# A change to a kernel

A Trainium2 kernel in Tile for eight cores. Each change is traced through the code before it is run; then its result is given, and at the end why.

## The inputs

From the reference program:

~~~python
D_MODEL = 1024
BATCH = 1
SEQ = 256
DEPTH = 4
GRID_W = 64
CTX_LEN = 256
N_MIXERS = 3
N_ATTN_LAYERS = (DEPTH + 2) // N_MIXERS
N_POOL_LAYERS = (DEPTH + 1) // N_MIXERS
N_RET_LAYERS = DEPTH // N_MIXERS
ATTN_HEADS = 16
ATTN_KV_HEADS = 4
ATTN_GROUP = ATTN_HEADS // ATTN_KV_HEADS
HEAD_DIM = D_MODEL // ATTN_HEADS
WINDOW = 128
ATTN_BLOCK = 128
ROPE_BASE = 10000.0
NEG_INF = -1e30
POOL_WINDOWS = (2, 4, 8, 16)
POOL_GROUPS = len(POOL_WINDOWS)
POOL_GROUP_DIM = D_MODEL // POOL_GROUPS
RET_HEADS = 4
RET_DK = D_MODEL // RET_HEADS
RET_DV = 2 * RET_DK
RET_CHUNK = 128
RET_BWD_OFFSET = 0.5
FFN_HIDDEN = ((8 * D_MODEL + 3 * 256 - 1) // (3 * 256)) * 256
NORM_EPS = 1e-6
kernel_name = 'hybrid_interleaved_dit_block'
_drawn_inputs = setup_float32
def setup_float32(seed: int = 0) -> dict:
    key = jax.random.key(0)
    ks = jax.random.split(key, 20)
    def nrm(k, shape, scale):
        return jax.random.normal(k, shape, jnp.float32) * scale
    qkv_cols = (ATTN_HEADS + 2 * ATTN_KV_HEADS) * HEAD_DIM
    ret_cols = 2 * RET_HEADS * RET_DK + 3 * RET_HEADS * RET_DV
    return {
        'x': nrm(ks[0], (BATCH, SEQ, D_MODEL), 1.0),
        'c': nrm(ks[1], (BATCH, D_MODEL), 1.0),
        'ctx': nrm(ks[2], (BATCH, CTX_LEN, D_MODEL), 1.0),
        'c_ctx': nrm(ks[3], (D_MODEL,), 1.0),
        'ada_w': nrm(ks[4], (DEPTH, D_MODEL, 6 * D_MODEL), 0.5 * D_MODEL ** -0.5),
        'ada_b': nrm(ks[5], (DEPTH, 6 * D_MODEL), 0.02),
        'norm_mix': 1.0 + nrm(ks[6], (DEPTH, D_MODEL), 0.1),
        'norm_ffn': 1.0 + nrm(ks[7], (DEPTH, D_MODEL), 0.1),
        'attn_w_qkv': nrm(ks[8], (N_ATTN_LAYERS, D_MODEL, qkv_cols), D_MODEL ** -0.5),
        'attn_w_o': nrm(ks[9], (N_ATTN_LAYERS, ATTN_HEADS * HEAD_DIM, D_MODEL), (ATTN_HEADS * HEAD_DIM) ** -0.5),
        'attn_q_norm': 1.0 + nrm(ks[10], (N_ATTN_LAYERS, HEAD_DIM), 0.1),
        'attn_k_norm': 1.0 + nrm(ks[11], (N_ATTN_LAYERS, HEAD_DIM), 0.1),
        'attn_sink': nrm(ks[12], (N_ATTN_LAYERS, ATTN_HEADS), 1.0),
        'pool_w': nrm(ks[13], (N_POOL_LAYERS, POOL_GROUPS, POOL_GROUP_DIM, POOL_GROUP_DIM), POOL_GROUP_DIM ** -0.5),
        'pool_scale': 1.0 + nrm(ks[14], (N_POOL_LAYERS, D_MODEL), 0.1),
        'ret_w_in': nrm(ks[15], (N_RET_LAYERS, D_MODEL, ret_cols), D_MODEL ** -0.5),
        'ret_w_o': nrm(ks[16], (N_RET_LAYERS, RET_HEADS * RET_DV, D_MODEL), (RET_HEADS * RET_DV) ** -0.5),
        'ffn_w_gate': nrm(ks[17], (DEPTH, D_MODEL, FFN_HIDDEN), D_MODEL ** -0.5),
        'ffn_w_up': nrm(ks[18], (DEPTH, D_MODEL, FFN_HIDDEN), D_MODEL ** -0.5),
        'ffn_w_down': nrm(ks[19], (DEPTH, FFN_HIDDEN, D_MODEL), FFN_HIDDEN ** -0.5),
    }
def setup_float32(seed=0):
    import zlib
    import numpy as np
    out = dict(_drawn_inputs(seed))
    spreads = {}
    factors = {'attn_q_norm': 8.0, 'attn_k_norm': 8.0, 'attn_sink': 8.0}
    for name, (base, spread) in spreads.items():
        noise = np.random.default_rng([zlib.crc32(name.encode()), seed]).standard_normal(out[name].shape)
        drawn = base * np.exp(spread * noise) if base else spread * noise
        out[name] = jnp.asarray(drawn.astype(out[name].dtype))
    for name, factor in factors.items():
        out[name] = (out[name] * factor).astype(out[name].dtype)
    return out
def setup_inputs():
    return {k: jnp.asarray(v).astype(jnp.bfloat16) for k, v in setup_float32(0).items()}
~~~

## The kernel

This version passes the check below. Parts that the changes do not touch are left out, as marked.

~~~python
import math
import numpy as np
import ml_dtypes
import concourse.bass as bass
import concourse.tile as tile
from concourse import mybir
BF = mybir.dt.bfloat16
F32 = mybir.dt.float32
I32 = mybir.dt.int32
AF = mybir.ActivationFunctionType
ALU = mybir.AluOpType
AX = mybir.AxisListType
ALL = [list(range(8))]
CORES = ("core_a", "core_b", "hbm")
LAT, CTX = 0, 1
# ... lines 16 to 22 stand in the diff
        "x": (None, CORES, None),
        "ctx": (None, CORES, None),
        "ada_w": (None, None, CORES),
# ... lines 26 to 34 left out
def _tables():
    bf = ml_dtypes.bfloat16
    t = {}
    ident = np.eye(128, dtype=np.float32)
# ... lines 39 to 52 left out
    for h in range(4):
# ... lines 54 to 59 left out
        bc = np.exp((256 - d) * lb)
# ... lines 61 to 77 left out
def kernel(tc, ins, outs):
# ... lines 79 to 83 left out
    with contextlib.ExitStack() as st:
        W = st.enter_context(tc.sbuf_pool(name="weights", bufs=1))
# ... lines 86 to 94 stand in the diff
        queue = []
        def pump(budget, after=None):
            while queue and budget > 0:
                size, issue = queue.pop(0)
                budget -= size
                d = issue()
                if after is not None:
                    tc.add_manual_dep(
                        d.ins,
                        after.ins.name,
                        mybir.DependencyInfo(mybir.DependencyClass.Sync, mybir.DependencyReason.DATA),
                        reason="pace weight loads",
                    )
        def pump_until(key):
            while key not in loaded:
                assert queue
                queue.pop(0)[1]()
        loaded = set()
        def load(size, out, in_, done=None):
# ... lines 114 to 124 left out
        ident = cb[:, 0:128]
        nc.scalar.dma_start(out=rows1[16:40, :], in_=ins["ada_b"][:, :].rearrange("l (m f) -> (l m) f", f=128))
        lazy = {}
        def tile_of(key, make):
            def get():
                if key not in lazy:
                    lazy[key] = make()
                return lazy[key]
# ... lines 133 to 144 stand in the diff
        tokx = SC.tile([64, 1024], BF, name="tokx", tag="scr")
        nc.scalar.dma_start(out=tokx[0:32, :], in_=ins["x"][0])
        nc.scalar.dma_start(out=tokx[32:64, :], in_=ins["ctx"][0])
# ... lines 148 to 151 left out
        wqkv, wo, g3raw, sink = {}, {}, {}, {}
        def load_attn(a):
            wqkv[a] = W.tile([128, 8, 256], BF, name=f"wqkv{a}")
            src = ins["attn_w_qkv"]
            g3raw[a] = W.tile([128, 2, 64], BF, name=f"g3raw{a}")
# ... lines 157 to 166 left out
            wo[a] = W.tile([128, 1024], BF, name=f"wo{a}")
            load(262144, lambda: wo[a][:], ins["attn_w_o"][a], ("attn", a))
        wg, wu, wd = {}, {}, {}
        def load_ffn(l):
            wg[l] = tile_of(("wg", l), lambda: W.tile([128, 8, HID], BF, name=f"wg{l}", tag=f"wg{l % 2}"))
# ... lines 172 to 182 stand in the diff
                    2048 * n,
                    lambda c=c, n=n: wd[l]()[0:n, c, :],
                    ins["ffn_w_down"][l, o : o + n, :],
                    ("ffn", l) if c == 2 else None,
# ... lines 187 to 205 left out
        wr = W.tile([128, 8, 1280], BF, name="wr", tag="wr")
# ... lines 207 to 227 left out
        wro = W.tile([128, 2, 1024], BF, name="wro")
# ... lines 229 to 234 left out
        nc.vector.memset(ones[:], 1.0)
        def bc(ap, n):
# ... lines 237 to 254 stand in the diff
            if flip[0]:
                if scale is None:
                    nc.scalar.copy(out, in_)
# ... lines 258 to 264 left out
        def gather(dst, src):
            sem = cc.sems[next(turn)]
            inc = cc.remote_dma_broadcast_einops(dst, src, remote_sem=sem, repeat="R p f -> S p R f")
            cc.wait_inc(sem, inc, acquire=[dst])
        def alltoall(dst, src):
            sem = cc.sems[next(turn)]
            inc = cc.remote_dma_broadcast_einops(dst, src, remote_sem=sem, rearrange="R p S f -> S p R f")
            cc.wait_inc(sem, inc, acquire=[dst])
        hbuf = [A1.tile([128, 8, 512], BF, name=f"h{s}") for s in range(2)]
        rbuf = [A1.tile([128, 8, 256], BF, name=f"rv{s}") for s in range(2)]
        hpbuf = [A1.tile([128, 8, 64], BF, name=f"hpr{s}") for s in range(2)]
        yrbuf = [A1.tile([128, 8, 32], BF, name=f"yr{s}") for s in range(2)]
        srbuf = [A1.tile([128, 8, 4], F32, name=f"sr{s}") for s in range(2)]
# ... lines 278 to 283 stand in the diff
        nc.vector.tensor_copy(cols1[:], tp1[:, 0:40])
        th0 = W.tile([128, 16], F32, name="th0")
        nc.scalar.activation(th0[:], cols1[:, 0:16], AF.Tanh, scale=0.5)
# ... lines 287 to 293 stand in the diff
            nc.tensor.transpose(tpx[:, 64 * k : 64 * k + 64], tokx[:, 128 * k : 128 * k + 128], ident[0:64, 0:64])
        for s in range(2):
            t = W.tile([128, 8, 32], F32, name=f"xr{s}")
            nc.vector.tensor_copy(t[:], tpx[:, 0:512].rearrange("p (k s t) -> p s k t", k=8, s=2)[:, s])
            xr.append(t)
        tp2 = PT.tile([128, 1024], BF, name="tp")
# ... lines 300 to 302 left out
        ada, amod = {}, {}
        def conditioning(l):
            pump_until(("ada", l))
            ps = PS.tile([128, 512], F32, name="sm")
            v = ps[:, 0:12].rearrange("p (m s) -> p m s", s=2)
# ... lines 308 to 314 stand in the diff
                snd[:].rearrange("p (m s) -> p m s", s=2), v, bc(cols1[:, 16 + 6 * l : 22 + 6 * l], 2), ALU.add
            )
            a = adabuf[l]
            gather(a[:], snd[:])
            ada[l] = a[:].rearrange("p r (m s) -> p (r m) s", s=2)
            am = W.tile([128, 2, 8, 2], F32, name=f"amod{l}")
            for w, part in ((0, 1), (1, 4)):
                nc.vector.scalar_tensor_tensor(
                    am[:, w],
                    ada[l][:, 8 * part : 8 * part + 8, :],
                    1.0,
                    bc(gains[:, 32 * w + 8 * l : 32 * w + 8 * l + 8], 2),
                    ALU.add,
                    ALU.mult,
                )
            amod[l] = am
# ... lines 331 to 349 stand in the diff
            if split:
                hf = SC.tile([128, 8, 32], F32, name="hf", tag="scr")
                nc.vector.tensor_tensor(hf[:], xn[:], sh, ALU.add)
                nc.scalar.copy(hv[:, 0], hf[:])
                nc.vector.tensor_tensor(hv[:, 1], hf[:], hv[:, 0], ALU.subtract)
            else:
                nc.vector.tensor_tensor(hv[:, 0], xn[:], sh, ALU.add)
# ... lines 357 to 375 stand in the diff
                            start=c == 0,
                            stop=c == n - 1,
                        )
                for i in range(2):
                    m = 2 * mp + i
                    evac(
                        yv[:, :, m, :],
# ... lines 383 to 417 stand in the diff
                for j in range(3):
                    nc.gpsimd.tensor_tensor(C[:, b, j, :], rope[:, 0, b, :], g3[:, j, :], ALU.mult)
                    nc.gpsimd.tensor_tensor(S[:, b, j, 0:32], rope[:, 1, b, 0:32], g3[:, j, 32:64], ALU.mult)
                    nc.gpsimd.tensor_tensor(S[:, b, j, 32:64], rope[:, 1, b, 32:64], g3[:, j, 0:32], ALU.mult)
            snk = W.tile([128, 2], F32, name=f"snk{a}")
# ... lines 423 to 445 stand in the diff
            sq = SC.tile([128, 2, 3, 64], F32, name="qsq", tag="scr")
            nc.scalar.activation(sq[:, :, j0:3, :], src, AF.Square)
            ms = A2.tile([128, 2, 3], F32, name="qms")
# ... lines 449 to 453 left out
            xn = SC.tile([128, 2, 3, 64], F32, name="qxn", tag="scr")
            nc.vector.tensor_tensor(xn[:, :, j0:3], src, bc(rs[:, :, j0:3], 64), ALU.mult)
            qf = SC.tile([128, 2, 3, 64], F32, name="qf", tag="scr")
# ... lines 457 to 460 left out
            else:
                t1 = SC.tile([128, 2, 3, 64], F32, name="qt1", tag="scr")
                t2 = SC.tile([128, 2, 3, 64], F32, name="qt2", tag="scr")
                nc.gpsimd.tensor_tensor(t1[:], xn[:], C[:], ALU.mult)
# ... lines 465 to 500 stand in the diff
            mx = A2.tile([128, 4], F32, name="mx")
# ... lines 502 to 508 stand in the diff
                        for z, k in enumerate(kT[h]):
                            nc.tensor.matmul(
# ... lines 511 to 516 left out
                        if masked:
                            o = 128 * (1 - b)
                            nc.tensor.matmul(
                                p[:, o : o + 128], lhsT=ident, rhs=cb[:, 128 + 128 * b : 256 + 128 * b], start=False, stop=True
# ... lines 521 to 552 stand in the diff
                        lhsT=keys[c // 2][1][:, c % 2, :],
                        rhs=pT[:, 128 * c : 128 * c + 128],
# ... lines 555 to 567 stand in the diff
                    sh.rearrange("p (g k) t -> p g k t", k=2),
                    ALU.add,
# ... lines 570 to 575 stand in the diff
                for k in range(2):
                    nc.tensor.matmul(
# ... lines 578 to 580 left out
                        start=k == 0,
                        stop=k == 1,
# ... lines 583 to 588 stand in the diff
            y = A1.tile([128, 8, 32], BF, name=f"y{s}")
# ... lines 590 to 608 stand in the diff
                    nc.scalar.copy(t[:], pv)
                else:
                    t1 = SC.tile([128, 2, 256], F32, name="rt1", tag="scr")
                    t2 = SC.tile([128, 2, 256], F32, name="rt2", tag="scr")
                    nc.vector.tensor_tensor(t1[:], pv, rrope[:, 0:1, :].to_broadcast([128, 2, 256]), ALU.mult)
                    nc.vector.tensor_tensor(t2[:], pv, rrope[:, 1:2, :].to_broadcast([128, 2, 256]), ALU.mult)
                    nc.gpsimd.tensor_tensor(t[:, 0], t1[:, 0], t2[:, 1], ALU.subtract)
# ... lines 616 to 640 stand in the diff
                        )
                    for d in range(2):
                        if src == 0:
                            off, q0, n = own[(d, kb)]
                        else:
                            off, q0, n = 768 + 512 * d + 256 * kb, 0, 256
# ... lines 647 to 665 stand in the diff
                        nc.tensor.matmul(
                            py[:, 256 * d : 256 * d + 256],
# ... lines 668 to 673 left out
                for d in range(2):
                    nc.scalar.activation(
                        junk[:, 256 * d : 256 * d + 256],
                        py[:, 256 * d : 256 * d + 256],
                        AF.Square,
# ... lines 679 to 744 stand in the diff
        for q in range(4):
# ... lines 746 to 751 left out
        of = rbuf[CTX]
        gather(of[:], ob[:])
        for q in range(4):
            eng = nc.sync if q % 2 else nc.scalar
# ... lines 756 to 759 left out
~~~

## The check

Each version is built for the chip and then run in the instruction-level simulator with its race detector on. The run must end, and the outputs must be finite and agree with the reference within bounds. A version can fail by a data race, a semaphore race, a deadlock, NaN or inf, wrong values, a read of memory that it has not written, or a refusal by the build. The simulator fills memory that was never written with NaN and refuses most reads of bytes that still belong to an earlier tile. Tile gives a tile its slot at its first write; tiles of one tag take their slots in the order in which the code first writes them, while other ready work may be reordered; a deadlock over slots is found when the kernel is built.

## Change 1, to the kernel above

~~~diff
--- before.py
+++ after.py
@@ -16,7 +16,7 @@
 EPS = 1e-6
 HID = 352
 NSEM = 36
-PACE = 1100000
+PIECE = 200000
 CH = [(0, 128), (128, 128), (256, 96)]
 def input_shard_spec():
     return {
@@ -86,9 +86,9 @@
         A1 = st.enter_context(tc.sbuf_pool(name="acts", bufs=1))
         A2 = st.enter_context(tc.sbuf_pool(name="acts2", bufs=2))
         SC = st.enter_context(tc.sbuf_pool(name="scratch", bufs=6))
-        PB = st.enter_context(tc.psum_pool(name="pbig", bufs=5))
+        PB = st.enter_context(tc.psum_pool(name="pbig", bufs=4))
         PS = st.enter_context(tc.psum_pool(name="psmall", bufs=2))
-        PT = st.enter_context(tc.psum_pool(name="ptr", bufs=1))
+        PT = st.enter_context(tc.psum_pool(name="ptr", bufs=2))
         def bank(dtype=F32):
             t = PB.tile([128, 512], F32, name="bank")
             return t
@@ -133,12 +133,12 @@
             return get
         def load_ada(l):
             t = tile_of(("ada", l), lambda: A2.tile([128, 8, 768], BF, name="adaw"))
-            for q in range(4):
+            for q in range(8):
                 load(
-                    393216,
-                    lambda q=q: t()[:, 2 * q : 2 * q + 2, :],
-                    ins["ada_w"][l, 256 * q : 256 * q + 256, :].rearrange("(k p) n -> p k n", p=128),
-                    ("ada", l) if q == 3 else None,
+                    196608,
+                    lambda q=q: t()[:, q, :],
+                    ins["ada_w"][l, 128 * q : 128 * q + 128, :],
+                    ("ada", l) if q == 7 else None,
                 )
         load_ada(0)
         pump(10**9)
@@ -172,11 +172,11 @@
             wu[l] = tile_of(("wu", l), lambda: W.tile([128, 8, HID], BF, name=f"wu{l}", tag=f"wu{l % 2}"))
             wd[l] = tile_of(("wd", l), lambda: W.tile([128, 3, 1024], BF, name=f"wd{l}", tag=f"wd{l % 2}"))
             for w, src in ((wg, "ffn_w_gate"), (wu, "ffn_w_up")):
-                for q in range(2):
+                for q in range(4):
                     load(
-                        360448,
-                        lambda w=w, q=q: w[l]()[:, 4 * q : 4 * q + 4, :],
-                        ins[src][l, 512 * q : 512 * q + 512, :].rearrange("(k p) n -> p k n", p=128),
+                        180224,
+                        lambda w=w, q=q: w[l]()[:, 2 * q : 2 * q + 2, :],
+                        ins[src][l, 256 * q : 256 * q + 256, :].rearrange("(k p) n -> p k n", p=128),
                     )
             for c, (o, n) in enumerate(CH):
                 load(
@@ -237,18 +237,18 @@
             return ap.unsqueeze(len(ap.shape)).to_broadcast(list(ap.shape) + [n])
         def rsqrt(ms, shape, name):
             u = A2.tile(shape, I32, name=name + "_u")
-            nc.vector.tensor_scalar(u[:], ms[:].bitcast(I32), 1, None, ALU.logical_shift_right)
-            nc.vector.tensor_scalar(u[:], u[:], -1.0, float(0x5F3759DF), ALU.mult, ALU.add)
+            nc.vector.tensor_scalar(u[:], ms[:].bitcast(I32), -0.5, float(0x5F3759DF), ALU.mult, ALU.add)
             y = u[:].bitcast(F32)
-            for it in range(2):
-                a = A2.tile(shape, F32, name=f"{name}_a{it}")
-                nc.vector.tensor_tensor(a[:], y, y, ALU.mult)
-                b = A2.tile(shape, F32, name=f"{name}_b{it}")
-                nc.vector.scalar_tensor_tensor(b[:], a[:], -0.5, ms[:], ALU.mult, ALU.mult)
-                z = A2.tile(shape, F32, name=f"{name}_z{it}")
-                nc.vector.scalar_tensor_tensor(z[:], b[:], 1.5, y, ALU.add, ALU.mult)
-                y = z[:]
+            a = A2.tile(shape, F32, name=f"{name}_a")
+            nc.vector.tensor_tensor(a[:], y, y, ALU.mult)
+            e = A2.tile(shape, F32, name=f"{name}_e")
+            nc.vector.tensor_tensor(e[:], a[:], ms[:], ALU.mult)
+            q = A2.tile(shape, F32, name=f"{name}_q")
+            nc.vector.scalar_tensor_tensor(q[:], e[:], -10.0 / 3.0, e[:], ALU.add, ALU.mult)
+            z = A2.tile(shape, F32, name=f"{name}_z")
+            nc.vector.scalar_tensor_tensor(z[:], q[:], 5.0, y, ALU.add, ALU.mult)
             return z
+        RS = 0.375
         flip = [0]
         def evac(out, in_, scale=None):
             flip[0] ^= 1
@@ -278,6 +278,7 @@
         adabuf = [W.tile([128, 8, 12], F32, name=f"ada{l}") for l in range(4)]
         everything = [*hbuf, *rbuf, *hpbuf, *yrbuf, *srbuf, *adabuf]
         cc = st.enter_context(tc.collective(replica_groups=ALL, shared_outs=[t[:] for t in everything], sems=NSEM))
+        st.enter_context(tc.manual_schedule(engines={mybir.EngineType.PE}))
         tp1 = PT.tile([128, 1024], BF, name="tp")
         nc.tensor.transpose(tp1[:, 0:40], rows1[:, :], ident[0:40, 0:40])
         cols1 = W.tile([128, 40], F32, name="cols1")
@@ -287,7 +288,9 @@
         cnd = W.tile([128, 16], F32, name="cnd")
         nc.vector.scalar_tensor_tensor(cnd[:], th0[:], 1.0, cols1[:, 0:16], ALU.add, ALU.mult)
         cond = W.tile([128, 8, 2], BF, name="cond")
-        nc.vector.tensor_scalar(cond[:].rearrange("p k s -> p s k"), cnd[:].rearrange("p (s k) -> p s k", s=2), 0.5, None, ALU.mult)
+        nc.vector.tensor_scalar(
+            cond[:].rearrange("p k s -> p s k"), cnd[:].rearrange("p (s k) -> p s k", s=2), 0.5, None, ALU.mult
+        )
         xr = []
         tpx = PT.tile([128, 1024], BF, name="tp")
         for k in range(8):
@@ -308,7 +311,11 @@
             for m in range(6):
                 for k in range(8):
                     nc.tensor.matmul(
-                        v[:, m, :], lhsT=lazy[("ada", l)][:, k, 128 * m : 128 * m + 128], rhs=cond[:, k, :], start=k == 0, stop=k == 7
+                        v[:, m, :],
+                        lhsT=lazy[("ada", l)][:, k, 128 * m : 128 * m + 128],
+                        rhs=cond[:, k, :],
+                        start=k == 0,
+                        stop=k == 7,
                     )
             snd = W.tile([128, 12], F32, name=f"adas{l}")
             nc.vector.tensor_tensor(
@@ -331,19 +338,22 @@
         def norm(s, l, w):
             sq = SC.tile([128, 8, 32], BF, name=f"sq{s}", tag="scr")
             nc.scalar.activation(sq[:], xr[s][:], AF.Square)
+            yield ("need", ("ada", l))
+            xa = SC.tile([128, 8, 32], F32, name=f"xa{s}", tag="scr")
+            nc.vector.scalar_tensor_tensor(xa[:], xr[s][:], RS, bc(amod[l][:, w, :, s], 32), ALU.mult, ALU.mult)
+            yield ("wait", 800)
             ps = PS.tile([128, 512], F32, name="sm")
             for k in range(8):
                 nc.tensor.matmul(ps[:, 0:32], lhsT=ones[:], rhs=sq[:, k, :], start=k == 0, stop=k == 7)
+            yield 300
             ms = A2.tile([128, 32], F32, name=f"ms{s}")
             nc.vector.tensor_scalar(ms[:], ps[:, 0:32], 1.0 / 1024, EPS, ALU.mult, ALU.add)
             rstd = rsqrt(ms, [128, 32], f"n{s}")
-            xa = SC.tile([128, 8, 32], F32, name=f"xa{s}", tag="scr")
-            nc.vector.tensor_tensor(xa[:], xr[s][:], bc(amod[l][:, w, :, s], 32), ALU.mult)
             xn = SC.tile([128, 8, 32], F32, name=f"xn{s}", tag="scr")
             nc.vector.tensor_tensor(xn[:], xa[:], rstd[:].unsqueeze(1).to_broadcast([128, 8, 32]), ALU.mult)
             return xn, bc(ada[l][:, 24 * w : 24 * w + 8, s], 32)
         def norm_gather(s, l, w, split=False):
-            xn, sh = norm(s, l, w)
+            xn, sh = yield from norm(s, l, w)
             z = 2 if split else 1
             hs = A1.tile([128, 512], BF, name=f"hs{s}")
             hv = hs[:, 0 : 256 * z].rearrange("p (t k z) -> p z k t", k=8, z=z)
@@ -357,19 +367,18 @@
             h = hbuf[s][:].rearrange("p r f -> p (r f)")[:, 0 : 2048 * z]
             gather(h.rearrange("p (r f) -> p r f", r=8), hs[:, 0 : 256 * z])
             v = h.rearrange("p (r t k z) -> p z k (r t)", r=8, k=8, z=z)
+            yield ("wait", 6500 if split else 4800)
             return (v[:, 0], v[:, 1]) if split else v[:, 0]
-        def mm(out, lhsT, h, k, start, stop):
-            nc.tensor.matmul(out, lhsT=lhsT, rhs=h[:, k, :], start=start, stop=stop)
         def reduce_out(s, l, part, weights, rhs):
             n = len(rhs)
             ys = A1.tile([128, 8, 256], BF, name=f"ys{s}")
             yv = ys[:].rearrange("p r (m t) -> p r m t", m=8)
             for mp in range(4):
-                b = bank()
+                b = PB.tile([128, 512], F32, name="bank")
                 for i in range(2):
                     m = 2 * mp + i
                     for c in range(n):
-                        nc.tensor.matmul(
+                        d = nc.tensor.matmul(
                             b[:, 256 * i : 256 * i + 256],
                             lhsT=weights[c][:, 128 * m : 128 * m + 128],
                             rhs=rhs[c],
@@ -383,35 +392,55 @@
                         b[:, 256 * i : 256 * i + 256].rearrange("p (r t) -> p r t", r=8),
                         ada[l][:, 8 * part + m, s : s + 1],
                     )
+                pump(PIECE if n > 1 else 1, d)
+                yield 220 * n
             rv = rbuf[s]
             alltoall(rv[:], ys[:])
+            yield "urgent"
+            yield ("wait", 3300)
             ps = PS.tile([128, 512], F32, name="sm")
             for r in range(8):
-                d = nc.tensor.matmul(ps[:, 0:256], lhsT=ident, rhs=rv[:, r, :], start=r == 0, stop=r == 7)
-            pump(PACE, d)
+                nc.tensor.matmul(ps[:, 0:256], lhsT=ident, rhs=rv[:, r, :], start=r == 0, stop=r == 7)
+            yield 900
             xv = xr[s][:].rearrange("p k t -> p (k t)")
             nc.vector.tensor_tensor(xv, ps[:, 0:256], xv, ALU.add)
+            yield ("wait", 600)
         def ffn(s, l, h):
+            pump_until(("ffn", l))
+            yield "bulk"
             act = A1.tile([128, 3, 256], BF, name=f"act{s}")
             for c, (o, n) in enumerate(CH):
-                b = bank()
+                b = PB.tile([128, 512], F32, name="bank")
                 for i, w in enumerate((wg[l](), wu[l]())):
                     for k in range(8):
-                        mm(b[0:n, 256 * i : 256 * i + 256], w[:, k, o : o + n], h, k, k == 0, k == 7)
-                th = SC.tile([128, 256], F32, name="th", tag="scr")
-                nc.scalar.activation(th[0:n], b[0:n, 0:256], AF.Tanh, scale=0.5)
-                t2 = SC.tile([128, 256], F32, name="t2", tag="scr")
-                nc.vector.scalar_tensor_tensor(t2[0:n], th[0:n], 1.0, b[0:n, 0:256], ALU.add, ALU.mult)
+                        d = nc.tensor.matmul(
+                            b[0:n, 256 * i : 256 * i + 256],
+                            lhsT=w[:, k, o : o + n],
+                            rhs=h[:, k, :],
+                            start=k == 0,
+                            stop=k == 7,
+                        )
+                    pump(PIECE, d)
+                    if i == 0:
+                        th = SC.tile([128, 256], F32, name="th", tag="scr")
+                        nc.scalar.activation(th[0:n], b[0:n, 0:256], AF.Tanh, scale=0.5)
+                        t2 = SC.tile([128, 256], F32, name="t2", tag="scr")
+                        nc.vector.scalar_tensor_tensor(t2[0:n], th[0:n], 1.0, b[0:n, 0:256], ALU.add, ALU.mult)
+                    yield 880
                 nc.vector.scalar_tensor_tensor(act[0:n, c, :], t2[0:n], 0.5, b[0:n, 256:512], ALU.mult, ALU.mult)
-            reduce_out(
-                s, l, 5, [wd[l]()[0:n, c, :] for c, (o, n) in enumerate(CH)], [act[0:n, c, :] for c, (o, n) in enumerate(CH)]
+            yield from reduce_out(
+                s,
+                l,
+                5,
+                [wd[l]()[0:n, c, :] for c, (o, n) in enumerate(CH)],
+                [act[0:n, c, :] for c, (o, n) in enumerate(CH)],
             )
         ropes = {}
         def attn_tables(a):
             g3 = W.tile([128, 3, 64], F32, name=f"g3{a}")
             for j in range(2):
-                nc.gpsimd.tensor_scalar(g3[:, j, :], g3raw[a][:, 0, :], 0.125, 0.0, ALU.mult, ALU.add)
-            nc.gpsimd.tensor_copy(g3[:, 2, :], g3raw[a][:, 1, :])
+                nc.gpsimd.tensor_scalar(g3[:, j, :], g3raw[a][:, 0, :], 0.125 * RS, 0.0, ALU.mult, ALU.add)
+            nc.gpsimd.tensor_scalar(g3[:, 2, :], g3raw[a][:, 1, :], RS, 0.0, ALU.mult, ALU.add)
             C = W.tile([128, 2, 3, 64], F32, name=f"ropeC{a}", tag="ropeC")
             S = W.tile([128, 2, 3, 64], F32, name=f"ropeS{a}", tag="ropeS")
             for b in range(2):
@@ -423,23 +452,26 @@
             nc.gpsimd.tensor_copy(snk[:], sink[a][:])
             ropes[a] = (g3, C, S, snk)
         def qkv(s, a, h, kv_only=False):
+            yield "bulk"
             g3, C, S, _ = ropes[a]
             split = isinstance(h, tuple)
             j0 = 2 if kv_only else 0
             off = 128 if kv_only else 0
-            pv = bank()
+            pv = PB.tile([128, 512], F32, name="bank")
             pvv = pv[:].rearrange("p (b n) -> p b n", b=2)
             for b in range(2):
                 for z, hz in enumerate(h if split else (h,)):
                     end = 192 if z else 256
                     for k in range(8):
-                        nc.tensor.matmul(
+                        d = nc.tensor.matmul(
                             pv[:, 256 * b + off : 256 * b + end],
                             lhsT=hz[:, k, 128 * b : 128 * b + 128],
                             rhs=wqkv[a][:, k, off:end],
                             start=k == 0 and z == 0,
                             stop=k == 7 and (z == 1 or not split),
                         )
+                    pump(PIECE, d)
+                    yield 880
             v = A1.tile([128, 2, 64], BF, name=f"v{s}")
             nc.scalar.copy(v[:], pvv[:, :, 192:256])
             src = pvv[:, :, off:192].rearrange("p b (j d) -> p b j d", d=64)
@@ -465,36 +497,40 @@
                 nc.vector.tensor_tensor(t2[:, :, :, 0:32], xn[:, :, :, 32:64], S[:, :, :, 0:32], ALU.mult)
                 nc.vector.tensor_tensor(t2[:, :, :, 32:64], xn[:, :, :, 0:32], S[:, :, :, 32:64], ALU.mult)
                 nc.vector.tensor_tensor(qf[:], t1[:], t2[:], ALU.add)
-            tp = PT.tile([128, 1024], BF, name="tp")
+            qk = A1.tile([128, 2, 4, 128], BF, name="qk")
             if split:
-                qk = A1.tile([128, 2, 4, 128], BF, name="qk")
                 nc.scalar.copy(qk[:, :, 0:3, 0:64], qf[:])
                 nc.vector.tensor_tensor(qk[:, :, 0:2, 64:128], qf[:, :, 0:2], qk[:, :, 0:2, 0:64], ALU.subtract)
                 nc.vector.tensor_tensor(qk[:, :, 3, 0:64], qf[:, :, 2], qk[:, :, 2, 0:64], ALU.subtract)
                 nc.vector.tensor_copy(qk[:, :, 2:4, 64:128], qk[:, :, 2:4, 0:64])
-                for b in range(2):
-                    for j in range(4):
-                        nc.tensor.transpose(tp[:, 256 * j + 128 * b : 256 * j + 128 * b + 128], qk[:, b, j, :], ident)
-                kT = A1.tile([128, 2, 256], BF, name=f"kT{s}")
+            else:
+                if not kv_only:
+                    nc.scalar.copy(qk[:, :, 0, :].rearrange("p b (j d) -> p b j d", d=64), qf[:, :, 0:2])
+                for i in range(2):
+                    nc.vector.tensor_copy(qk[:, :, 1, 64 * i : 64 * i + 64], qf[:, :, 2])
+            yield "urgent"
+            yield ("wait", 4500)
+            tp = PT.tile([128, 1024], BF, name="tp")
+            cols = range(4) if split else range(1 if kv_only else 0, 2)
+            for b in range(2):
+                for j in cols:
+                    nc.tensor.transpose(tp[:, 256 * j + 128 * b : 256 * j + 128 * b + 128], qk[:, b, j, :], ident)
+            yield 120 * len(cols)
+            kT = A1.tile([128, 2, 256], BF, name=f"kT{s}")
+            qT = A1.tile([128, 2, 256], BF, name=f"qT{s}")
+            if split:
                 nc.vector.tensor_copy(kT[:].rearrange("p z t -> p (z t)"), tp[:, 512:1024])
-                qT = A1.tile([128, 2, 256], BF, name=f"qT{s}")
                 nc.scalar.copy(qT[:].rearrange("p z t -> p (z t)"), tp[:, 0:512])
-                return [qT[:, h] for h in range(2)], [[kT[:, z] for z in range(2)]] * 2, v
-            qk = A1.tile([128, 2, 4, 128], BF, name="qk")
-            nc.scalar.copy(qk[:, :, 0, 64 * j0 : 128].rearrange("p b (j d) -> p b j d", d=64), qf[:, :, j0:2]) if j0 == 0 else None
-            for i in range(2):
-                nc.vector.tensor_copy(qk[:, :, 1, 64 * i : 64 * i + 64], qf[:, :, 2])
-            for b in range(2):
-                for j in range(1 if kv_only else 0, 2):
-                    nc.tensor.transpose(tp[:, 256 * j + 128 * b : 256 * j + 128 * b + 128], qk[:, b, j, :], ident)
-            kT = A1.tile([128, 2, 256], BF, name=f"kT{s}")
-            nc.vector.tensor_copy(kT[:, 0], tp[:, 256:512])
-            ks = [[kT[64 * h : 64 * h + 64, 0]] for h in range(2)]
-            if kv_only:
-                return None, ks, v
-            qT = A1.tile([128, 2, 256], BF, name=f"qT{s}")
-            nc.scalar.copy(qT[:, 0], tp[:, 0:256])
-            return [qT[64 * h : 64 * h + 64, 0] for h in range(2)], ks, v
+                qs, ks = [qT[:, h] for h in range(2)], [[kT[:, z] for z in range(2)]] * 2
+            else:
+                nc.vector.tensor_copy(kT[:, 0], tp[:, 256:512])
+                ks = [[kT[64 * h : 64 * h + 64, 0]] for h in range(2)]
+                qs = None
+                if not kv_only:
+                    nc.scalar.copy(qT[:, 0], tp[:, 0:256])
+                    qs = [qT[64 * h : 64 * h + 64, 0] for h in range(2)]
+            yield ("wait", 700)
+            return qs, ks, v
         def attend(s, l, a, qT, keys):
             snk = ropes[a][3]
             nk = 256 * len(keys)
@@ -502,7 +538,7 @@
             sc = []
             for h in range(2):
                 for b in range(2):
-                    p = bank()
+                    p = PB.tile([128, 512], F32, name="bank")
                     q = qT[h][:, 128 * b : 128 * b + 128]
                     for i, (kT, _) in enumerate(keys):
                         masked = s == LAT and i == 0
@@ -521,32 +557,39 @@
                             )
                     nc.vector.reduce_max(mx[:, 2 * h + b : 2 * h + b + 1], p[:, 0:nk], axis=AX.X)
                     sc.append(p)
+            yield 900 * len(keys)
             m = A2.tile([128, 2, 2], F32, name="m")
             nc.vector.tensor_tensor(m[:], mx[:].rearrange("p (h b) -> p h b", h=2), bc(snk[:], 2), ALU.max)
             nm = A2.tile([128, 4], F32, name="nm")
             nc.vector.tensor_scalar(nm[:], m[:].rearrange("p h b -> p (h b)"), -1.0, None, ALU.mult)
             ds = A2.tile([128, 4], F32, name="ds")
             nc.vector.tensor_tensor(ds[:].rearrange("p (h b) -> p h b", h=2), bc(snk[:], 2), m[:], ALU.subtract)
-            es = A2.tile([128, 4], F32, name="es")
-            nc.scalar.activation(es[:], ds[:], AF.Exp)
             den = A2.tile([128, 4], F32, name="den")
             rc = A2.tile([128, 4], F32, name="rc")
-            po = bank()
+            po = PS.tile([128, 512], F32, name="sm")
+            pn = []
             for i in range(4):
-                h, b = divmod(i, 2)
                 pr = A1.tile([128, 512], BF, name=f"pr{i}")
                 nc.scalar.activation(
                     pr[:, 0:nk], sc[i][:, 0:nk], AF.Exp, bias=nm[:, i : i + 1], accum_out=den[:, i : i + 1]
                 )
+                if i == 0:
+                    es = A2.tile([128, 4], F32, name="es")
+                    nc.scalar.activation(es[:], ds[:], AF.Exp)
                 nc.vector.tensor_tensor(den[:, i : i + 1], den[:, i : i + 1], es[:, i : i + 1], ALU.add)
                 nc.vector.reciprocal(rc[:, i : i + 1], den[:, i : i + 1])
-                pn = SC.tile([128, 512], BF, name="pn", tag="scr")
-                nc.vector.tensor_scalar(pn[:, 0:nk], pr[:, 0:nk], rc[:, i : i + 1], None, ALU.mult)
+                nc.vector.tensor_scalar(pr[:, 0:nk], pr[:, 0:nk], rc[:, i : i + 1], None, ALU.mult)
+                pn.append(pr)
+            yield ("wait", 3400 if nk > 256 else 2400)
+            for i in range(4):
+                h, b = divmod(i, 2)
                 tp = PT.tile([128, 1024], BF, name="tp")
                 for c in range(nk // 128):
-                    nc.tensor.transpose(tp[:, 128 * c : 128 * c + 128], pn[:, 128 * c : 128 * c + 128], ident)
+                    nc.tensor.transpose(tp[:, 128 * c : 128 * c + 128], pn[i][:, 128 * c : 128 * c + 128], ident)
                 pT = SC.tile([128, 512], BF, name="pT", tag="scr")
                 evac(pT[:, 0:nk], tp[:, 0:nk])
+                yield 60 * nk // 128
+                yield ("wait", 600)
                 for c in range(nk // 128):
                     nc.tensor.matmul(
                         po[64 * h : 64 * h + 64, 128 * b : 128 * b + 128],
@@ -555,13 +598,15 @@
                         start=c == 0,
                         stop=c == nk // 128 - 1,
                     )
+                yield 60 * nk // 128
             oT = A1.tile([128, 256], BF, name=f"oT{s}")
             nc.vector.tensor_copy(oT[:], po[:, 0:256])
-            reduce_out(s, l, 2, [wo[a][:, :]], [oT[:]])
+            yield ("wait", 500)
+            yield from reduce_out(s, l, 2, [wo[a][:, :]], [oT[:]])
         def pool(s, l):
-            xn, sh = norm(s, l, 0)
+            xn, sh = yield from norm(s, l, 0)
             hs = A1.tile([128, 4, 2, 64], BF, name=f"hp{s}")
-            for d, eng in ((0, nc.vector), (1, nc.gpsimd)):
+            for d, eng in ((0, nc.vector), (1, nc.vector)):
                 eng.tensor_tensor(
                     hs[:, :, d, :].rearrange("p g (t k) -> p g k t", k=2),
                     xn[:].rearrange("p (g k) t -> p g k t", k=2),
@@ -570,6 +615,7 @@
                 )
             hp = hpbuf[s]
             alltoall(hp[:], hs[:].rearrange("p g d f -> p (g d) f"))
+            yield ("wait", 4500)
             hv = hp[:].rearrange("p r (t k) -> p k (r t)", k=2)
             pu = PS.tile([128, 512], F32, name="sm")
             for b in range(2):
@@ -583,6 +629,8 @@
                     )
             u = A1.tile([128, 2, 128], BF, name=f"u{s}")
             nc.scalar.copy(u[:], pu[:, 0:256].rearrange("p (b n) -> p b n", b=2))
+            yield 250
+            yield ("wait", 500)
             py = PS.tile([128, 512], F32, name="sm")
             for b in range(2):
                 nc.tensor.matmul(py[:, 0:256], lhsT=u[:, b, :], rhs=bandt[:, b, :], start=b == 0, stop=b == 1)
@@ -590,19 +638,30 @@
             nc.vector.tensor_tensor(y[:].rearrange("p r t -> p (r t)"), py[:, 0:256], icnt[:], ALU.mult)
             yr = yrbuf[s]
             alltoall(yr[:], y[:])
+            yield 250
             gp = A2.tile([128, 8], F32, name=f"gp{s}")
             nc.vector.tensor_tensor(gp[:], ada[l][:, 16:24, s], gains[:, 64:72], ALU.mult)
+            yield ("wait", 2200)
             t = SC.tile([128, 8, 32], F32, name=f"yt{s}", tag="scr")
             nc.vector.tensor_tensor(t[:], yr[:], bc(gp[:], 32), ALU.mult)
             nc.vector.tensor_tensor(xr[s][:], xr[s][:], t[:], ALU.add)
         def ret_project(s, h):
+            yield "bulk"
             qk = []
             for j in range(2):
-                p = bank()
+                p = PB.tile([128, 512], F32, name="bank")
                 for c in range(2):
                     o = 256 * j + 128 * c
                     for k in range(8):
-                        mm(p[:, 256 * c : 256 * c + 256], wr[:, k, o : o + 128], h, k, k == 0, k == 7)
+                        d = nc.tensor.matmul(
+                            p[:, 256 * c : 256 * c + 256],
+                            lhsT=wr[:, k, o : o + 128],
+                            rhs=h[:, k, :],
+                            start=k == 0,
+                            stop=k == 7,
+                        )
+                    pump(PIECE, d)
+                    yield 880
                 t = A1.tile([128, 2, 256], BF, name=f"rqk{s}{j}")
                 pv = p[:].rearrange("p (c t) -> p c t", c=2)
                 if s == CTX:
@@ -616,25 +675,40 @@
                     nc.gpsimd.tensor_tensor(t[:, 1], t1[:, 1], t2[:, 0], ALU.add)
                 qk.append(t)
             v = A1.tile([128, 2, 256], BF, name=f"rv_{s}")
-            pv = bank()
+            pv = PB.tile([128, 512], F32, name="bank")
             for b in range(2):
                 for k in range(8):
-                    nc.tensor.matmul(
+                    d = nc.tensor.matmul(
                         pv[:, 256 * b : 256 * b + 256],
                         lhsT=h[:, k, 128 * b : 128 * b + 128],
                         rhs=wr[:, k, 512:768],
                         start=k == 0,
                         stop=k == 7,
                     )
+                pump(PIECE, d)
+                yield 880
             nc.scalar.copy(v[:], pv[:].rearrange("p (b n) -> p b n", b=2))
-            return qk[0], qk[1], v
-        def ret_mix(s, l, h, qT, keys):
+            sgs = []
+            for b in range(2):
+                pg = PB.tile([128, 512], F32, name="bank")
+                for k in range(8):
+                    d = nc.tensor.matmul(
+                        pg[:], lhsT=h[:, k, 128 * b : 128 * b + 128], rhs=wr[:, k, 768:1280], start=k == 0, stop=k == 7
+                    )
+                pump(2 * PIECE, d)
+                th = SC.tile([128, 512], F32, name="rth", tag="scr")
+                nc.scalar.activation(th[:], pg[:], AF.Tanh, scale=0.5)
+                sg = A1.tile([128, 512], BF, name=f"rsg{b}")
+                nc.vector.scalar_tensor_tensor(sg[:], th[:], 1.0, pg[:], ALU.add, ALU.mult)
+                sgs.append(sg)
+                yield 1740
+            return qk[0], qk[1], v, sgs
+        def ret_mix(s, l, qT, sgs, keys):
             ps = {0: [], 1: []}
             own = {(0, 0): (0, 0, 256), (0, 1): (256, 128, 128), (1, 0): (384, 0, 128), (1, 1): (512, 0, 256)}
             for src, (kT, v) in reversed(list(enumerate(keys))):
-                p = bank()
-                p2 = bank()
-                for kb, t in ((0, p), (1, p2)):
+                for kb in range(2):
+                    t = PB.tile([128, 512], F32, name="bank")
                     for c in range(2):
                         nc.tensor.matmul(
                             t[:, 0:256], lhsT=kT[:, c, 128 * kb : 128 * kb + 128], rhs=qT[:, c, :], start=c == 0, stop=c == 1
@@ -647,19 +721,12 @@
                         w = A1.tile([128, 256], BF, name=f"rw{src}{kb}{d}")
                         nc.vector.tensor_tensor(w[:, 0:n], t[:, q0 : q0 + n], decay[:, off : off + n], ALU.mult)
                         ps[d].append((v[:, kb, :], w, q0, n))
+                    yield 220
+            yield ("wait", 900)
             st4 = A2.tile([128, 4], F32, name=f"st{s}")
             am = []
             for b in range(2):
-                pg = bank()
-                for k in range(8):
-                    nc.tensor.matmul(
-                        pg[:], lhsT=h[:, k, 128 * b : 128 * b + 128], rhs=wr[:, k, 768:1280], start=k == 0, stop=k == 7
-                    )
-                th = SC.tile([128, 512], F32, name="rth", tag="scr")
-                nc.scalar.activation(th[:], pg[:], AF.Tanh, scale=0.5)
-                sg = A1.tile([128, 512], BF, name="rsg")
-                nc.vector.scalar_tensor_tensor(sg[:], th[:], 1.0, pg[:], ALU.add, ALU.mult)
-                py = bank()
+                py = PB.tile([128, 512], F32, name="bank")
                 for d in range(2):
                     use = [e for e in ps[d] if e[2] <= 128 * b < e[2] + e[3]]
                     for i, (vv, w, q0, n) in enumerate(use):
@@ -679,66 +746,126 @@
                         accum_out=st4[:, 2 * b + d : 2 * b + d + 1],
                     )
                 a = A1.tile([128, 512], F32, name=f"ra{b}")
-                nc.vector.tensor_tensor(a[:], py[:], sg[:], ALU.mult)
+                nc.vector.tensor_tensor(a[:], py[:], sgs[b][:], ALU.mult)
                 am.append(a)
+                yield 800
             sr = srbuf[s]
             gather(sr[:], st4[:])
+            yield "urgent"
+            yield ("wait", 2500)
             sp = A2.tile([128, 8, 4], F32, name="sp")
             nc.vector.tensor_tensor(sp[:], sr[:], bc(pairs[:], 4), ALU.mult)
             ms = A2.tile([128, 4], F32, name="rms")
             nc.vector.reduce_sum(ms[:], sp[:].rearrange("p r f -> p f r"), axis=AX.X)
-            nc.vector.tensor_scalar(ms[:], ms[:], 4.0 / 512, 4.0 * EPS, ALU.mult, ALU.add)
+            k2 = 4.0 * (8.0 / 3.0) ** 2
+            nc.vector.tensor_scalar(ms[:], ms[:], k2 / 512, k2 * EPS, ALU.mult, ALU.add)
             rs = rsqrt(ms, [128, 4], "r")
             tp = PT.tile([128, 1024], BF, name="tp")
+            zs = []
             for b in range(2):
                 z1 = SC.tile([128, 256], F32, name="z1", tag="scr")
                 nc.vector.tensor_scalar(z1[:], am[b][:, 0:256], rs[:, 2 * b : 2 * b + 1], None, ALU.mult)
-                z = SC.tile([128, 256], BF, name="z", tag="scr")
+                z = A2.tile([128, 256], BF, name="z")
                 nc.vector.scalar_tensor_tensor(z[:], am[b][:, 256:512], rs[:, 2 * b + 1 : 2 * b + 2], z1[:], ALU.mult, ALU.add)
+                zs.append(z)
+            yield ("wait", 3200)
+            for b in range(2):
                 for c in range(2):
-                    nc.tensor.transpose(tp[:, 256 * c + 128 * b : 256 * c + 128 * b + 128], z[:, 128 * c : 128 * c + 128], ident)
+                    nc.tensor.transpose(
+                        tp[:, 256 * c + 128 * b : 256 * c + 128 * b + 128], zs[b][:, 128 * c : 128 * c + 128], ident
+                    )
             zT = A1.tile([128, 2, 256], BF, name=f"zT{s}")
             nc.scalar.copy(zT[:], tp[:, 0:512].rearrange("p (c t) -> p c t", c=2))
-            reduce_out(s, l, 2, [wro[:, c, :] for c in range(2)], [zT[:, c, :] for c in range(2)])
+            yield 250
+            yield ("wait", 600)
+            yield from reduce_out(s, l, 2, [wro[:, c, :] for c in range(2)], [zT[:, c, :] for c in range(2)])
+        kv = {}
+        def stream(s):
+            for l in range(4):
+                last = l == 3
+                kind = l % 3
+                if kind == 0:
+                    a = l // 3
+                    h = yield from norm_gather(s, l, 0, split=not last)
+                    yield ("need", ("tables", a))
+                    q, k, v = yield from qkv(s, a, h, kv_only=last and s == CTX)
+                    kv[l, s] = (k, v)
+                    done.add(("kv", l, s))
+                    if s == CTX:
+                        if last:
+                            return
+                        yield from attend(s, l, a, q, [kv[l, s]])
+                    else:
+                        yield ("need", ("kv", l, CTX))
+                        yield from attend(s, l, a, q, [kv[l, LAT], kv[l, CTX]])
+                elif kind == 1:
+                    pump_until("pool")
+                    yield from pool(s, l)
+                else:
+                    h = yield from norm_gather(s, l, 0)
+                    pump_until("ret")
+                    q, k, v, sg = yield from ret_project(s, h)
+                    kv[l, s] = (k, v)
+                    done.add(("kv", l, s))
+                    if s == LAT:
+                        yield ("need", ("kv", l, CTX))
+                    yield from ret_mix(s, l, q, sg, [kv[l, LAT], kv[l, CTX]] if s == LAT else [kv[l, CTX]])
+                done.add(("mixed", l, s))
+                h = yield from norm_gather(s, l, 1)
+                yield from ffn(s, l, h)
+                done.add(("out", l, s))
+        def conditions():
+            yield "idle"
+            for l in range(1, 4):
+                yield ("need", ("mixed", l - 1, CTX))
+                conditioning(l)
+                yield 1400
+                yield ("wait", 3000)
+                done.add(("ada", l))
+                if l == 3:
+                    yield ("need", ("mixed", 2, LAT))
+                    pump_until(("attn", 1))
+                    attn_tables(1)
+                    done.add(("tables", 1))
         conditioning(0)
         pump_until(("attn", 0))
         attn_tables(0)
-        for l in range(4):
-            last = l == 3
-            kind = l % 3
-            if kind == 0:
-                a = l // 3
-                pump_until(("attn", a))
-                hc = norm_gather(CTX, l, 0, split=not last)
-                hl = norm_gather(LAT, l, 0, split=not last)
-                qc, kc, vc = qkv(CTX, a, hc, kv_only=last)
-                ql, kl, vl = qkv(LAT, a, hl)
-                if not last:
-                    attend(CTX, l, a, qc, [(kc, vc)])
-                attend(LAT, l, a, ql, [(kl, vl), (kc, vc)])
-            elif kind == 1:
-                pump_until("pool")
-                pool(CTX, l)
-                pool(LAT, l)
-            else:
-                pump_until("ret")
-                hc = norm_gather(CTX, l, 0)
-                hl = norm_gather(LAT, l, 0)
-                qc, kc, vc = ret_project(CTX, hc)
-                ret_mix(CTX, l, hc, qc, [(kc, vc)])
-                ql, kl, vl = ret_project(LAT, hl)
-                ret_mix(LAT, l, hl, ql, [(kl, vl), (kc, vc)])
-            pump_until(("ffn", l))
-            if l < 3:
-                conditioning(l + 1)
-                if l == 2:
-                    pump_until(("attn", 1))
-                    attn_tables(1)
-            if not last:
-                hc = norm_gather(CTX, l, 1)
-                ffn(CTX, l, hc)
-            hl = norm_gather(LAT, l, 1)
-            ffn(LAT, l, hl)
+        done = {("ada", 0), ("tables", 0)}
+        RANK = {"urgent": 0, "bulk": 1, "idle": 2}
+        runs = [
+            dict(gen=stream(CTX), rank=0, ready=0, need=None, last=0),
+            dict(gen=stream(LAT), rank=0, ready=0, need=None, last=0),
+            dict(gen=conditions(), rank=2, ready=0, need=None, last=0),
+        ]
+        now, tick = 0, 0
+        while runs:
+            live = [r for r in runs if r["need"] is None or r["need"] in done]
+            able = [r for r in live if r["ready"] <= now]
+            if not able:
+                now = min(r["ready"] for r in live)
+                continue
+            r = min(able, key=lambda r: (r["rank"], -r["last"]))
+            tick += 1
+            r["last"], r["need"] = tick, None
+            while True:
+                try:
+                    y = next(r["gen"])
+                except StopIteration:
+                    runs.remove(r)
+                    break
+                if isinstance(y, str):
+                    r["rank"] = RANK[y]
+                    continue
+                if isinstance(y, tuple) and y[0] == "wait":
+                    r["ready"] = now + y[1]
+                elif isinstance(y, tuple):
+                    if y[1] in done:
+                        continue
+                    r["need"] = y[1]
+                else:
+                    now += y
+                    r["ready"] = now
+                break
         xb = A1.tile([128, 8, 32], BF, name="xb")
         nc.vector.tensor_copy(xb[:], xr[LAT][:])
         pt = PT.tile([128, 1024], BF, name="tp")
~~~

### Trace

1. Hunks in order.
- `PACE` becomes `PIECE = 200000`.
- Pools: PB goes 5→4, PT 1→2, PS stays 2, so 8 PSUM banks.
- `load_ada` is cut into 8 pieces, gate/up loads into 4.
- `rsqrt`: one cubic step, with `RS = 0.375`.
- `manual_schedule` is put on PE.
- `norm`, `norm_gather`, `reduce_out`, `ffn`, `qkv`, `attend`, `pool`, `ret_project` and `ret_mix` become generators.
- `po` moves to PS; `pn` is replaced by `pr{i}` in place; the `z` tile moves to A2.
- The retention gate moves into `ret_project`, with tiles `rsg{b}` in A1 (bufs=1).
- A Python scheduler interleaves the CTX stream, the LAT stream and `conditions`.

2. Loads. `ada_w[l, 128q:128q+128, :]` fills `t()[:, q, :]`, which is [128,768]. q=0, 3 and 7 cover rows 0, 384 and 896, and the marker sits at q=7. Gate/up with q=0..3 covers k pairs 0-1 to 6-7, rows 0 to 1023. Complete.

3. `rsqrt` value. With e = y²x, z = y(e² − 10e/3 + 5), and 0.375z = y(15 − 10e + 3e²)/8, the cubic step. So z is 8/3 of the root. `norm` multiplies by RS in `xa`; `attn_tables` puts RS in all three g3 rows; `ret_mix` scales ms by 4(8/3)², giving 1/(2·rms) as before. The bit trick −0.5·bits + magic equals the old shift up to fp32 rounding. The values hold.

4. Semaphores. The number of collectives: conditioning 4, mixer norms 6, ffn norms 7, mixer reductions 5, ffn reductions 7, pool 4, retention 2, final 1. That is 36 = NSEM. CTX still returns in layer 3 before `attend`. The lines building `turn` are left out, but the count is not raised.

5. Could a remote write overtake a read of `hbuf[s]`? Each core's next send in stream s derives from its reads of `hbuf[s]`, and the next gather needs all eight `rbuf` pieces. The final gather to `rbuf[CTX]` follows LAT layer 3, which needs CTX keys from every core. Closed by data flow.

6. Layer 0, scheduler by hand. Both streams reach ready=800; the larger `last` wins, so LAT goes first: ready 7600, CTX 7900. LAT does one `qkv` group (8480), CTX at rank 0 preempts and runs to 12000, writes `qk`, ready 16500. LAT runs to 14640 and writes `qk`, the same single slot, so that write waits for CTX's transposes. These come at 16500 in PE order, LAT's at 19140. No cycle here.

7. `attend`. CTX writes pr0..3 before 20980; LAT scores at 20320 take four banks, and LAT's exps need pr0..3. CTX's transposes come next on PE, from 22120, and use PT, PS and `scr`, not PB. They free `pr`, then LAT's exps free PB before CTX's `reduce_out` at 25980 needs it. Feasible.

8. `scr`, 6 slots. Held over yields are at most `sq` and `xa` per stream. At `qkv`, xn, t1, t2 and qf plus two from the other stream make 6. Fits.

9. Layers 0 ffn to 1, carried on. CTX enters ffn at 38620, LAT preempts at 43020; LAT's layer 1 starts at 55960, CTX's at 60160. The layer 1 ffns end with CTX ready 87260 and LAT 89900. `conditions` finishes ada 2 at 89600. In layer 2 the gathers leave CTX ready at 95900, LAT at 97300.

10. `ret_project`. CTX starts at 95900, turns bulk, and does two groups to 97660. LAT is rank 0 and ready at 97300, so it is picked. Its `yield "bulk"` only continues, and as `-r["last"]` favours the latest runner, LAT keeps running through all of its 8760 to 106420. It thus writes `rsg0` and `rsg1` first, then stops at `("need", ("kv", 2, CTX))`.

11. CTX resumes and issues its gate matmuls, pg0 and pg1. Its `sg = A1.tile([128, 512], BF, name=f"rsg{b}")` has one slot per name, held by LAT until LAT's `tensor_tensor(a[:], py[:], sgs[b][:], ...)`. So CTX's pg0 and pg1 cannot be read by the `sg` instruction: two of four PB banks stay occupied.

12. CTX marks kv at 113420 and goes on into `ret_mix`, one key, src=0. Its two `t` banks drain into rw000, rw001, rw010, rw011. These are read only by CTX's `py` matmuls, after `("wait", 900)`: ready 114760.

13. LAT is now able, and runs four trips of 220, 113860 to 114740. src=1: kb=0 and kb=1 write rw10x and rw11x, free names, and both banks drain. src=0, kb=0: `t` takes a bank, but `w = A1.tile([128, 256], BF, name=f"rw{src}{kb}{d}")` is rw000, still CTX's. kb=1 likewise with rw010. Both banks stay occupied. LAT waits until 115640.

14. CTX at 114760 issues `py = PB.tile(...)`. Occupied: CTX pg0, CTX pg1, LAT t(0,0), LAT t(0,1), that is 4 of 4. Who could free one? pg0/pg1 need rsg0/rsg1, which need LAT's `a`, which needs LAT's `py`, later in the fixed PE order and itself a later "bank" tile. LAT's t banks need rw000/rw010, read by CTX's `py` matmuls, which need this very bank. The cycle closes.

15. Can reordering break it? VectorE and ScalarE work may move, but every blocked instruction there lacks a slot, not priority. PE order is fixed by `st.enter_context(tc.manual_schedule(engines={mybir.EngineType.PE}))`, and tiles of tag "bank" are first written in code order. Does a different arrival help? If CTX ran its whole `ret_project` first, LAT's pg0/pg1 would wait on CTX's rsg and LAT's t banks on rw00x, and CTX's py would again lack a bank. Before the change, the whole CTX `ret_mix` preceded LAT's projection in code, so neither name was held across streams.

16. Remaining: `pool` moves one add from GpSimd to VectorE, SBUF operands, legal. `po` in PS has LAT's and CTX's copies and a transient `ps`; CTX's `po` is copied out before CTX's `ps`, so two slots suffice. `z` in A2 has two slots for b=0 and 1, and the other stream's pair can wait for the first pair's transposes.

17. Weighing: arithmetic, loads, semaphores and cross-core reuse hold. The one fault is the slot cycle over PB with `rsg{b}` and `rw0{kb}{d}` in layer 2, independent of run-time timing because the interleaving is fixed in Python. It would be found when the kernel is built. Residual doubt rests on the hand-run clock and on left-out lines. The forecast is a deadlock.

Verdict before the run: it deadlocks (chance of passing: 12 in 100).

### Result

The version deadlocked.

~~~text
concourse.bass_interp.DeadlockException: Deadlock detected!
Tile rsg0_1893 (needed by I-1894, InstTensorScalarPtr from kernel.py::702) is waiting for a slot of tag 'rsg0' (without tag= or offset=, a tile's tag is its name) of pool 'acts' (bufs=1); all of that tag's slots are held by rsg0_1827.
Tile rsg1_1906 (needed by I-1907, InstTensorScalarPtr from kernel.py::702) is waiting for a slot of tag 'rsg1' (without tag= or offset=, a tile's tag is its name) of pool 'acts' (bufs=1); all of that tag's slots are held by rsg1_1840.
Tile rw000_1939 (needed by I-1940, InstTensorTensor from kernel.py::722) is waiting for a slot of tag 'rw000' (without tag= or offset=, a tile's tag is its name) of pool 'acts' (bufs=1); all of that tag's slots are held by rw000_1911.
Tile bank_1951 (needed by I-1952, InstMatmult from kernel.py::733) is waiting for a slot of tag 'bank' (without tag= or offset=, a tile's tag is its name) of pool 'pbig' (bufs=4); all of that tag's slots are held by bank_1882, bank_1895, bank_1936, bank_1943.
Tile rw010_1946 (needed by I-1947, InstTensorTensor from kernel.py::722) is waiting for a slot of tag 'rw010' (without tag= or offset=, a tile's tag is its name) of pool 'acts' (bufs=1); all of that tag's slots are held by rw010_1918.
If the tiles on a line above must be live at the same time, raise bufs= for their tag or give some of them another tag.
Core 0, ins I-1942, InstTensorTensor from kernel.py::722 deadlocked waiting for instruction I-1940, InstTensorTensor from kernel.py::722 to start in instruction I-1942
Core 0, ins I-1949, InstTensorTensor from kernel.py::722 deadlocked waiting for instruction I-1947, InstTensorTensor from kernel.py::722 to start in instruction I-1949
Core 0, ins I-1953, InstMatmult from kernel.py::733 deadlocked waiting for instruction I-1952, InstMatmult from kernel.py::733 to start in instruction I-1953
[cut]
~~~

## Trying a fix

Steps 10 to 14 found this. Tiles rsg0_1893 and rsg1_1906 keep bank_1882 and bank_1895; rw000_1939 and rw010_1946 keep bank_1936 and bank_1943; bank_1951 is CTX's `py`. The streams need separate gate and weight slots; idle `pr` slots avoid extra SBUF.

~~~diff
--- before.py
+++ after.py
@@ -699,5 +699,5 @@
                 th = SC.tile([128, 512], F32, name="rth", tag="scr")
                 nc.scalar.activation(th[:], pg[:], AF.Tanh, scale=0.5)
-                sg = A1.tile([128, 512], BF, name=f"rsg{b}")
+                sg = A1.tile([128, 512], BF, name=f"rsg{s}{b}", tag=f"pr{2 * s + b}")
                 nc.vector.scalar_tensor_tensor(sg[:], th[:], 1.0, pg[:], ALU.add, ALU.mult)
                 sgs.append(sg)
@@ -719,5 +719,5 @@
                         else:
                             off, q0, n = 768 + 512 * d + 256 * kb, 0, 256
-                        w = A1.tile([128, 256], BF, name=f"rw{src}{kb}{d}")
+                        w = A1.tile([128, 256], BF, name=f"rw{s}{src}{kb}{d}")
                         nc.vector.tensor_tensor(w[:, 0:n], t[:, q0 : q0 + n], decay[:, off : off + n], ALU.mult)
                         ps[d].append((v[:, kb, :], w, q0, n))
~~~

CTX's gate and LAT's score banks now drain into slots that the other stream does not hold, so `py` gets a bank. The gates reuse pr0 to pr3, idle between layers 0 and 3. Dropping two rsg tags saves 2048 bytes per partition; four added rw tags cost 2048. The still shared `ra{b}` is freed by VectorE work that needs no bank. A hidden fault in layer 3 or at the end remains possible, but passing is likelier. Chance of passing: 76 in 100.

The patched version passed the check.

The build now orders every instruction and the check passes, so neither the shared `ra{b}` nor layer 3 hid a second fault there; it was not run on a chip. The patch cures the fault for the check and keeps the interleaving. Its `pr` reuse adds an order between the gates and `attend`'s tiles. "The streams need separate gate and weight slots" is untested: neither split ran alone, and the gate split would already release CTX's two gate banks.

## Why change 1 failed

The message prints the deciding rule: without `tag=` or `offset=`, a tile's tag is its name, and a tile's first write waits while all slots of the tag are held. Pool `acts` has bufs=1, so a name without a stream index is one slot for both streams. In the kernel before the change, all of CTX's `ret_mix` preceded LAT's `ret_project`, and each gate was made beside its `py`.

On a chip. The build stops while the instructions are being ordered, so no program exists and nothing reaches a chip.

The trace in hindsight. Steps 10 to 14 decided it. Their clock recounts: LAT projects from 97660 to 106420, CTX marks its keys at 113420, LAT's four trips end at 114740, and CTX's `py` comes at 114760.

Step 8 is false: "Held over yields are at most `sq` and `xa` per stream". `t2` in `ffn` and `pT` in `attend` are held over yields too, one each, so the count still stays within two per stream.

Step 15's other arrival order is not run. Step 4 rests partly on the left-out `turn` lines, though its sum of 36 recounts. The patched version's pass bears out what steps 6 to 8 conclude about `qk`, `pr` and `scr`: none of them deadlocks.

To carry over. When a change interleaves two streams that used to run one after the other, list every tag that both streams write and whose tiles are held across a yield, and compare its bufs with the tiles that can be live at once. Where slots are short, follow the fixed PE order to see whether instructions waiting for them keep other slots that the holder still needs, as the PSUM banks were kept here.
